# Loading the first left operands of the down projection ahead of their split, at the end of the up-projection loop

A Trainium2 kernel in Tile, reviewed for correctness before it was run.

## The reference

~~~python
import math
import jax, jax.numpy as jnp
from jax import lax
import numpy as np
D_MODEL = 1024
BATCH = 1
SEQ = 1024
DEPTH = 1
SSD_D_INNER = 1024
SSD_HEAD_DIM = 64
SSD_HEADS = SSD_D_INNER // SSD_HEAD_DIM
SSD_GROUPS = 2
SSD_D_STATE = 128
SSD_CONV = 4
SSD_CHUNK = 128
SSD_CONV_DIM = SSD_D_INNER + 2 * SSD_GROUPS * SSD_D_STATE
SSD_NORM_EPS = 1e-5
DA_HEADS = 8
DA_HEAD_DIM = 64
DA_WIDTH = DA_HEADS * 2 * DA_HEAD_DIM
ROPE_THETA = 500000.0
ROPE_DIM = DA_HEAD_DIM // 4
Q_BLOCK = 128
SUBLN_EPS = 1e-5
D_FF = 2816
FFN_CONV = 3
N_BRANCH = 2
NORM_EPS = 1e-6
IN_SPLITS = (
    SSD_D_INNER,
    SSD_D_INNER + SSD_CONV_DIM,
    SSD_D_INNER + SSD_CONV_DIM + SSD_HEADS,
    SSD_D_INNER + SSD_CONV_DIM + SSD_HEADS + DA_WIDTH,
    SSD_D_INNER + SSD_CONV_DIM + SSD_HEADS + 2 * DA_WIDTH,
    SSD_D_INNER + SSD_CONV_DIM + SSD_HEADS + 3 * DA_WIDTH,
)
IN_WIDTH = SSD_D_INNER + SSD_CONV_DIM + SSD_HEADS + 3 * DA_WIDTH + N_BRANCH * D_MODEL
kernel_name = 'hybrid_ssd_diffattn_gated_convffn'
def rms_norm(x, w, eps=NORM_EPS):
    xf = x.astype(jnp.float32)
    y = xf * lax.rsqrt(jnp.mean(xf * xf, axis=-1, keepdims=True) + eps)
    return (y * w.astype(jnp.float32)).astype(x.dtype)
def causal_dwconv(x, w, b):
    k, ch = w.shape
    y = lax.conv_general_dilated(x, w[:, None, :].astype(x.dtype), window_strides=(1,),
                                 padding=[(k - 1, 0)], dimension_numbers=('NWC', 'WIO', 'NWC'),
                                 feature_group_count=ch)
    return y + b.astype(x.dtype)
def rope_tables(seq):
    pos = jnp.arange(seq, dtype=jnp.float32)
    inv_freq = jnp.power(ROPE_THETA, -jnp.arange(0, ROPE_DIM, 2, dtype=jnp.float32) / ROPE_DIM)
    ang = pos[:, None] * inv_freq[None, :]
    return jnp.cos(ang), jnp.sin(ang)
def partial_rope(t, cos, sin):
    half = ROPE_DIM // 2
    r1 = t[..., :half].astype(jnp.float32)
    r2 = t[..., half:ROPE_DIM].astype(jnp.float32)
    cs, sn = cos[None, :, None, :], sin[None, :, None, :]
    rot = jnp.concatenate([r1 * cs - r2 * sn, r1 * sn + r2 * cs], axis=-1).astype(t.dtype)
    return jnp.concatenate([rot, t[..., ROPE_DIM:]], axis=-1)
def ssd_chunked(xs, dt, a, bm, cm):
    bsz, seq, nh, hp = xs.shape
    g, n = bm.shape[2], bm.shape[3]
    r = nh // g
    nc, l = seq // SSD_CHUNK, SSD_CHUNK
    xd = (xs.astype(jnp.float32) * dt[..., None]).reshape(bsz, nc, l, g, r, hp)
    la = (dt * a).reshape(bsz, nc, l, g, r)
    bc = bm.astype(jnp.float32).reshape(bsz, nc, l, g, n)
    cc = cm.astype(jnp.float32).reshape(bsz, nc, l, g, n)
    a_cum = jnp.cumsum(la, axis=2)
    seg = a_cum[:, :, :, None] - a_cum[:, :, None, :]
    causal = jnp.tril(jnp.ones((l, l), dtype=bool))[:, :, None, None]
    decay = jnp.exp(jnp.where(causal, seg, -jnp.inf))
    cb = jnp.einsum('bclgn,bcsgn->bclsg', cc, bc)
    y_diag = jnp.einsum('bclsgr,bcsgrp->bclgrp', cb[..., None] * decay, xd)
    decay_to_end = jnp.exp(a_cum[:, :, -1:] - a_cum)
    states = jnp.einsum('bclgn,bclgrp->bcgrpn', bc, xd * decay_to_end[..., None])
    chunk_decay = jnp.exp(a_cum[:, :, -1])
    def step(carry, inp):
        st, dec = inp
        return carry * dec[..., None, None] + st, carry
    init = jnp.zeros((bsz, g, r, hp, n), jnp.float32)
    _, prev = lax.scan(step, init, (jnp.swapaxes(states, 0, 1), jnp.swapaxes(chunk_decay, 0, 1)))
    prev = jnp.swapaxes(prev, 0, 1)
    y_off = jnp.einsum('bclgn,bcgrpn->bclgrp', cc, prev) * jnp.exp(a_cum)[..., None]
    return (y_diag + y_off).reshape(bsz, seq, nh, hp)
def ssd_branch(z, xbc, dt_raw, conv_w, conv_b, dt_bias, a_log, d_skip, norm_w):
    bsz, seq, _ = z.shape
    xbc = jax.nn.silu(causal_dwconv(xbc, conv_w, conv_b))
    xs, bm, cm = jnp.split(xbc, [SSD_D_INNER, SSD_D_INNER + SSD_GROUPS * SSD_D_STATE], axis=-1)
    xs = xs.reshape(bsz, seq, SSD_HEADS, SSD_HEAD_DIM)
    bm = bm.reshape(bsz, seq, SSD_GROUPS, SSD_D_STATE)
    cm = cm.reshape(bsz, seq, SSD_GROUPS, SSD_D_STATE)
    dt = jax.nn.softplus(dt_raw.astype(jnp.float32) + dt_bias.astype(jnp.float32))
    a = -jnp.exp(a_log.astype(jnp.float32))
    y = ssd_chunked(xs, dt, a, bm, cm)
    y = y + d_skip.astype(jnp.float32)[:, None] * xs.astype(jnp.float32)
    y = y.reshape(bsz, seq, SSD_D_INNER) * jax.nn.silu(z.astype(jnp.float32))
    yg = y.reshape(bsz, seq, SSD_GROUPS, SSD_D_INNER // SSD_GROUPS)
    yg = yg * lax.rsqrt(jnp.mean(yg * yg, axis=-1, keepdims=True) + SSD_NORM_EPS)
    return (yg.reshape(bsz, seq, SSD_D_INNER) * norm_w.astype(jnp.float32)).astype(z.dtype)
def diff_attention_branch(q, k, v, lq1, lk1, lq2, lk2, subln_w, cos, sin, lam_init):
    bsz, seq, _ = q.shape
    q = partial_rope(q.reshape(bsz, seq, 2 * DA_HEADS, DA_HEAD_DIM), cos, sin).transpose(0, 2, 1, 3)
    k = partial_rope(k.reshape(bsz, seq, 2 * DA_HEADS, DA_HEAD_DIM), cos, sin).transpose(0, 2, 1, 3)
    v = v.reshape(bsz, seq, DA_HEADS, 2 * DA_HEAD_DIM).transpose(0, 2, 1, 3)
    f32 = jnp.float32
    lam = (jnp.exp(jnp.sum(lq1.astype(f32) * lk1.astype(f32)))
           - jnp.exp(jnp.sum(lq2.astype(f32) * lk2.astype(f32))) + lam_init)
    scale = DA_HEAD_DIM ** -0.5
    outs = []
    for i in range(seq // Q_BLOCK):
        q0, q1 = i * Q_BLOCK, (i + 1) * Q_BLOCK
        s = jnp.einsum('bhqd,bhkd->bhqk', q[:, :, q0:q1], k[:, :, :q1]).astype(f32) * scale
        mask = jnp.arange(q1)[None, :] <= jnp.arange(q0, q1)[:, None]
        p = jax.nn.softmax(jnp.where(mask, s, -jnp.inf), axis=-1)
        p = p.reshape(bsz, DA_HEADS, 2, Q_BLOCK, q1)
        attn = (p[:, :, 0] - lam * p[:, :, 1]).astype(v.dtype)
        outs.append(jnp.einsum('bhqk,bhkd->bhqd', attn, v[:, :, :q1]))
    o = jnp.concatenate(outs, axis=2)
    o = rms_norm(o, subln_w, eps=SUBLN_EPS) * (1.0 - lam_init)
    return o.transpose(0, 2, 1, 3).reshape(bsz, seq, DA_WIDTH)
def setup_inputs(seed: int = 0) -> dict:
    key = jax.random.key(seed)
    ks = jax.random.split(key, 32)
    nrm = lambda k, shape, s: jax.random.normal(k, shape, jnp.float32) * s
    L = DEPTH
    dt0 = jnp.exp(jax.random.uniform(ks[7], (L, SSD_HEADS)) * (math.log(0.1) - math.log(0.001)) + math.log(0.001))
    return {
        'x': nrm(ks[0], (BATCH, SEQ, D_MODEL), 1.0),
        'c': nrm(ks[1], (BATCH, D_MODEL), 1.0),
        'w_ada': nrm(ks[2], (L, D_MODEL, 6 * D_MODEL), D_MODEL ** -0.5),
        'b_ada': nrm(ks[3], (L, 6 * D_MODEL), 0.02),
        'pre_norm1_w': 1.0 + nrm(ks[4], (L, D_MODEL), 0.05),
        'w_in': nrm(ks[5], (L, D_MODEL, IN_WIDTH), D_MODEL ** -0.5),
        'conv_ssd_w': nrm(ks[6], (L, SSD_CONV, SSD_CONV_DIM), SSD_CONV ** -0.5),
        'conv_ssd_b': nrm(ks[8], (L, SSD_CONV_DIM), 0.02),
        'dt_bias': dt0 + jnp.log(-jnp.expm1(-dt0)),
        'a_log': jnp.log(jax.random.uniform(ks[9], (L, SSD_HEADS), jnp.float32, 1.0, 16.0)),
        'd_skip': 1.0 + nrm(ks[10], (L, SSD_HEADS), 0.1),
        'ssd_norm_w': 1.0 + nrm(ks[11], (L, SSD_D_INNER), 0.05),
        'w_ssd_o': nrm(ks[12], (L, SSD_D_INNER, D_MODEL), SSD_D_INNER ** -0.5),
        'lambda_q1': nrm(ks[13], (L, DA_HEAD_DIM), 0.1),
        'lambda_k1': nrm(ks[14], (L, DA_HEAD_DIM), 0.1),
        'lambda_q2': nrm(ks[15], (L, DA_HEAD_DIM), 0.1),
        'lambda_k2': nrm(ks[16], (L, DA_HEAD_DIM), 0.1),
        'subln_w': 1.0 + nrm(ks[17], (L, 2 * DA_HEAD_DIM), 0.05),
        'w_attn_o': nrm(ks[18], (L, DA_WIDTH, D_MODEL), DA_WIDTH ** -0.5),
        'w_out': nrm(ks[19], (L, D_MODEL, D_MODEL), D_MODEL ** -0.5),
        'post_norm1_w': 1.0 + nrm(ks[20], (L, D_MODEL), 0.05),
        'pre_norm2_w': 1.0 + nrm(ks[21], (L, D_MODEL), 0.05),
        'w_up': nrm(ks[22], (L, D_MODEL, 2 * D_FF), D_MODEL ** -0.5),
        'conv_ffn_w': nrm(ks[23], (L, FFN_CONV, 2 * D_FF), FFN_CONV ** -0.5),
        'conv_ffn_b': nrm(ks[24], (L, 2 * D_FF), 0.02),
        'w_down': nrm(ks[25], (L, D_FF, D_MODEL), D_FF ** -0.5),
        'post_norm2_w': 1.0 + nrm(ks[26], (L, D_MODEL), 0.05),
    }
def reference(x, c, w_ada, b_ada, pre_norm1_w, w_in, conv_ssd_w, conv_ssd_b, dt_bias, a_log,
              d_skip, ssd_norm_w, w_ssd_o, lambda_q1, lambda_k1, lambda_q2, lambda_k2, subln_w,
              w_attn_o, w_out, post_norm1_w, pre_norm2_w, w_up, conv_ffn_w, conv_ffn_b, w_down,
              post_norm2_w):
    bsz, seq, _ = x.shape
    cos, sin = rope_tables(seq)
    for layer in range(DEPTH):
        lam_init = 0.8 - 0.6 * math.exp(-0.3 * layer)
        mod = jax.nn.silu(c) @ w_ada[layer] + b_ada[layer]
        sh1, sc1, g1, sh2, sc2, g2 = [m[:, None, :] for m in jnp.split(mod, 6, axis=-1)]
        h = rms_norm(x, pre_norm1_w[layer]) * (1.0 + sc1) + sh1
        proj = h @ w_in[layer]
        z, xbc, dt_raw, q, k, v, gates = jnp.split(proj, IN_SPLITS, axis=-1)
        y_ssd = ssd_branch(z, xbc, dt_raw, conv_ssd_w[layer], conv_ssd_b[layer], dt_bias[layer],
                           a_log[layer], d_skip[layer], ssd_norm_w[layer])
        y_att = diff_attention_branch(q, k, v, lambda_q1[layer], lambda_k1[layer], lambda_q2[layer],
                                      lambda_k2[layer], subln_w[layer], cos, sin, lam_init)
        gate_ssd, gate_att = jnp.split(jax.nn.sigmoid(gates), N_BRANCH, axis=-1)
        merged = gate_ssd * (y_ssd @ w_ssd_o[layer]) + gate_att * (y_att @ w_attn_o[layer])
        mix = merged @ w_out[layer]
        x = x + g1 * rms_norm(mix, post_norm1_w[layer])
        h2 = rms_norm(x, pre_norm2_w[layer]) * (1.0 + sc2) + sh2
        u = causal_dwconv(h2 @ w_up[layer], conv_ffn_w[layer], conv_ffn_b[layer])
        u_gate, u_val = jnp.split(u, 2, axis=-1)
        f = (jax.nn.gelu(u_gate, approximate=True) * u_val) @ w_down[layer]
        x = x + g2 * rms_norm(f, post_norm2_w[layer])
    return x
_drawn_inputs = setup_inputs
def setup_inputs(seed=0):
    import zlib
    import numpy as np
    out = dict(_drawn_inputs(seed))
    spreads = {}
    factors = {'conv_ssd_b': 7.216,
     'd_skip': 3.251,
     'lambda_q1': 5.786,
     'lambda_k1': 8.0,
     'lambda_q2': 5.696,
     'lambda_k2': 7.999,
     'subln_w': 3.504,
     'conv_ffn_b': 5.576}
    for name, (base, spread) in spreads.items():
        noise = np.random.default_rng([zlib.crc32(name.encode()), seed]).standard_normal(out[name].shape)
        drawn = base * np.exp(spread * noise) if base else spread * noise
        out[name] = __import__('jax').numpy.asarray(drawn.astype(out[name].dtype))
    for name, factor in factors.items():
        out[name] = (out[name] * factor).astype(out[name].dtype)
    return out
~~~

## The kernel before

This version passed the check below.

Parts that the change does not touch are left out, as marked.

~~~python
import math
from collections import deque
from contextlib import ExitStack
import numpy as np
import concourse.bass as bass
import concourse.tile as tile
from concourse import mybir
from concourse._compat import with_exitstack
F32 = mybir.dt.float32
F32R = mybir.dt.float32r
AF = mybir.ActivationFunctionType
ALU = mybir.AluOpType
AX = mybir.AxisListType
P = 128
D = 1024
S = 1024
HALF = 512
KD = D // P
NH = 16
NFF = 22
NSLOT = 43
LAM_INIT = 0.8 - 0.6 * math.exp(-0.3 * 0)
NEG = -1.0e30
V_B1S, V_B1C, V_PN1, V_CW, V_CB, V_SN, V_SUB, V_FW, V_FB = 0, 8, 16, 24, 72, 84, 92, 93, 225
V_BA, V_NM = 269, 301
V_DS = 333
NVEC = 341
R_DTB, R_AL, R_LAM = 0, 16, 32
NROW = 32 + 256
class Slots:
# ... lines 31 to 34 left out
    def get(self, name, dtype=F32, shape=(P, D)):
        k = self.free_list.pop(0)
        t = self.pool.tile(list(shape), dtype, tag=f"s{k}", name=name, bufs=1)
# ... lines 38 to 50 left out
def kernel_body(ctx: ExitStack, tc: tile.TileContext, a: dict, out: bass.AP, dbg=None):
    nc = tc.nc
    V, A, G, T, SP = nc.vector, nc.scalar, nc.gpsimd, nc.tensor, nc.sync
    cp = ctx.enter_context(tc.tile_pool(name="cp", bufs=1))
    wp = ctx.enter_context(tc.tile_pool(name="wp", bufs=1))
    sp = ctx.enter_context(tc.tile_pool(name="sp", bufs=1))
    pp = ctx.enter_context(tc.tile_pool(name="pp", bufs=1, space=bass.MemoryType.PSUM))
    dp = ctx.enter_context(tc.tile_pool(name="dp", bufs=1, space=bass.MemoryType.DRAM))
    SL = Slots(sp, NSLOT)
    def const(name, shape, dtype=F32):
        return cp.tile(shape, dtype, tag=name, name=name)
    pairs_of_banks = ExitStack()
    pmm = pairs_of_banks.enter_context(tc.tile_pool(name="pmm", bufs=1, space=bass.MemoryType.PSUM))
    def ps_mm(name):
        return pmm.tile([P, 2, HALF], F32, tag="mm", name=name, bufs=2)
    def ps_wa(name):
        return pp.tile([P, HALF], F32, tag="wa", name=name, bufs=2)
    def ps_wb(name):
        return pp.tile([P, HALF], F32, tag="wb", name=name, bufs=1)
    def ps_wc(name):
        return pp.tile([P, HALF], F32, tag="wc", name=name, bufs=1)
# ... lines 72 to 74 left out
    def load_block(ap, name):
        raw = wp.tile([P, KD, P], F32, tag="wraw", name=f"{name}_raw", bufs=3)
        SP.dma_start(raw.rearrange("p k c -> p (k c)"), ap)
        hi = wp.tile([P, KD, P], F32R, tag="whi", name=f"{name}_hi", bufs=4)
        lo = wp.tile([P, KD, P], F32R, tag="wlo", name=f"{name}_lo", bufs=4)
        split(hi, lo, raw)
        return hi, lo
    def load_moving(src, k0, nk, c0, w, name):
        raw = wp.tile([P, nk, w], F32, tag="wraw", name=f"{name}_raw", bufs=3)
        SP.dma_start(raw, src[k0 * P : (k0 + nk) * P, c0 : c0 + w].rearrange("(k p) c -> p k c", p=P))
        hi = wp.tile([P, nk, w], F32R, tag="whi", name=f"{name}_hi", bufs=4)
        lo = wp.tile([P, nk, w], F32R, tag="wlo", name=f"{name}_lo", bufs=4)
# ... lines 87 to 98 left out
    def dump(name, ap):
        if dbg is not None and name in dbg:
            SP.dma_start(dbg[name], ap)
    ident = const("ident", [P, P])
# ... lines 103 to 116 left out
    NADA = 8
# ... lines 118 to 122 left out
    KH = KD // 2
# ... lines 124 to 180 left out
    NF = len(firsts)
    raw0 = [wp.tile([P, KD, P], F32, tag="wraw", name=f"wf{b}_raw", bufs=3) for b in range(3)] + [raw3]
    w0 = [[wp.tile([P, KD, P], F32R, tag=f"w{n}", name=f"wf{b}_{n}", bufs=4) for n in ("hi", "lo")] for b in range(NF)]
# ... lines 184 to 201 left out
    def gate_load(j):
        gw[j] = wp.tile([P, KD, P], F32, tag="wraw", name=f"wgs{j}_raw", bufs=3)
        SP.dma_start(gw[j].rearrange("p k c -> p (k c)"), a["w_gate"][j])
    EN = mybir.EngineType
# ... lines 206 to 340 left out
    HX = {"b11": [hT[k][0] for k in range(KH)], "b21": [hT[k + KH][0] for k in range(KH)], "b22": [hT[k + KH][1] for k in range(KH)]}
# ... lines 342 to 349 left out
    zd = dp.tile([P, 8, KD, P], F32, tag="zd", name="zd")
    rsd = dp.tile([16, P], F32, tag="rsd", name="rsd")
    vd = [dp.tile([P, D], F32, tag=f"vd{i}", name=f"vd{i}") for i in range(8)]
    yd = dp.tile([P, KD, S], F32, tag="yd", name="yd")
    gsd = [dp.tile([P, S], F32, tag=f"gsd{j}", name=f"gsd{j}") for j in range(8)]
    gad = [dp.tile([P, S], F32, tag=f"gad{j}", name=f"gad{j}") for j in range(8)]
    msd = [dp.tile([P, S], F32, tag=f"msd{j}", name=f"msd{j}") for j in range(8)]
    atd = [dp.tile([P, S], F32, tag=f"atd{j}", name=f"atd{j}") for j in range(8)]
    x1d = [dp.tile([P, D], F32, tag=f"x1d{i}", name=f"x1d{i}") for i in range(8)]
    KF = NFF // 2
    gld = {n: dp.tile([P, KF, HALF], F32, tag=f"gld_{n}", name=f"gld_{n}") for n in ("a11", "a12", "a22")}
    gld |= {n: dp.tile([P, KF, 2, HALF], F32, tag=f"gld_{n}", name=f"gld_{n}") for n in ("s12", "s34")}
    wtd = {n: dp.tile([P, KF, 2, HALF], F32, tag=f"wtd_{n}", name=f"wtd_{n}") for n in ("12", "34")}
    qd = [dp.tile([P, S], F32, tag=f"qd{m}", name=f"qd{m}") for m in range(NH)]
    khd = [dp.tile([64, S], F32, tag=f"khd{m}", name=f"khd{m}") for m in range(NH)]
    kld = [dp.tile([64, S], F32, tag=f"kld{m}", name=f"kld{m}") for m in range(NH)]
    crowd = dp.tile([1, D], F32, tag="crowd", name="crowd")
    rowd = [dp.tile([1, D], F32, tag=f"rowd{i}", name=f"rowd{i}") for i in range(4)]
    xcd = dp.tile([P, 8, KD, P], F32, tag="xcd", name="xcd")
    h12d = [dp.tile([P, S], F32, tag=f"h12d{k}", name=f"h12d{k}") for k in range(KH)]
    def store_qk(kind, b, hi, lo):
# ... lines 371 to 374 left out
        else:
            r = 0
            while r < P:
                m, d0 = divmod((b - 2) * P + r, 48)
                n = min(48 - d0, P - r)
                pieces.append((m, 16 + d0, r, n))
                r += n
# ... lines 382 to 392 left out
    ZB = {"a11": (0, 0), "a12": (1, 0), "a21": (0, 1), "a22": (1, 1)}
    za, zw = {}, {}
    def fetch_z(n, kp, t=None):
        za[n, kp] = wp.tile([P, 2, HALF], F32, tag="wraw", name=f"wz{n}_{kp}_raw", bufs=3) if t is None else t
        r, c = ZB[n]
        SP.dma_start(za[n, kp], a["w_z"][KH * P * r + 2 * kp * P : KH * P * r + (2 * kp + 2) * P, c * HALF : (c + 1) * HALF].rearrange("(k p) c -> p k c", p=P))
    ZL = ("a11", "a12", "s2", "s1", "s3", "s4", "a22")
    def z_high(p, kp):
        zw[p, kp] = [wp.tile([P, 2, HALF], F32R, tag=f"w{n}", name=f"wz{p}_{kp}_{n}", bufs=4) for n in ("hi", "lo")]
# ... lines 402 to 409 left out
    def x_load():
        if not x_loads:
            return
        n, m = x_loads.pop(0)
        kind, i, j = pairs[m]
        src = {"gs": ("w_gate", "w_gate"), "xbc": ("w_xbc", "w_xbc"), "qk": ("w_q", "w_k")}[kind]["fv".index(n)]
        t = xw[n, m] = wp.tile([P, 2, KH, P], F32, tag="wraw", name=f"xw{n}{m}", bufs=3)
# ... lines 417 to 425 left out
    def x_split(m, p):
        i = 7 * m + p
        t = xhl[m, p] = wp.tile([P, 2, KH, P], F32R, tag=("whi", "wlo")[i % 2], name=f"xw{m}_{order[p][0]}", bufs=4)
        A.activation(t[:, 0], x_left(m, p), AF.Copy)
        V.tensor_tensor(t[:, 1], x_left(m, p), t[:, 0].bitcast(F32), op=ALU.subtract)
    def x_sum(m, i):
        if m >= len(pairs):
            return
        (a11, a12), (a21, a22) = [[xw[n, m][:, h] for h in range(2)] for n in "fv"]
        (s2, s1), (s3, s4) = [[t[:, h] for h in range(2)] for t in sab]
        o, x_, y_, op = ((s1, a21, a22, ALU.add), (s2, s1, a11, ALU.subtract), (s3, a11, a21, ALU.subtract), (s4, a12, s2, ALU.subtract))[i]
        V.tensor_tensor(o, x_, y_, op=op)
    def x_ahead(m, p):
# ... lines 439 to 443 left out
    def x_mms(m, p):
# ... lines 445 to 447 left out
        for k in range(KH):
            wh, wl = t[:, 0, k, :], t[:, 1, k, :]
            xh_, xl_ = HX[n][k][:, 0, :], HX[n][k][:, 1, :]
            T.matmul(o, wh, xh_, start=(k == 0 and first), stop=False, skip_group_check=not first)
            T.matmul(o, wh, xl_, start=False, stop=False, skip_group_check=not first)
            T.matmul(o, wl, xh_, start=False, stop=(k == KH - 1), skip_group_check=not first)
    n_ada, n_ald, ada0 = 0, 0, 0
    ada_of = {}
# ... lines 456 to 458 left out
    def ada_load():
        nonlocal n_ald
        if n_ald < 32:
            ada_of[n_ald] = adas[(n_ald - ada0) % len(adas)]
            SP.dma_start(ada_of[n_ald], a["w_ada2"][n_ald])
            n_ald += 1
    def ada_sum(load=True, in_place=False):
        nonlocal n_ada
        r, k = divmod(n_ada, KD)
        t = ada_of.pop(n_ada)
        V.scalar_tensor_tensor(t if in_place else prod2, t, 1.0, srow2, op0=ALU.mult, op1=ALU.mult, accum_out=mcol[:, r, k : k + 1])
        n_ada += 1
# ... lines 471 to 510 left out
    acd = dp.tile([2 * 8, D], F32, tag="acd", name="acd")
    aexp = const("aexp", [P, NH])
    CH = 8 * NH
    f = lambda t: t.rearrange("p c h -> p (c h)")
    def decays_a():
        t0 = f(sp0_)
        t1 = sp1_
        x_ = f(dtc)
        V.scalar_tensor_tensor(t0, x_, -1.0, x_, op0=ALU.mult, op1=ALU.min)
        yield
        A.activation(t0, t0, AF.Exp)
# ... lines 522 to 561 left out
    with tc.manual_schedule(engines={EN.PE, EN.DVE, EN.Activation, EN.SP}):
# ... lines 563 to 570 left out
        def gate_split(j):
            hi, lo = [wp.tile([P, KD, P], F32R, tag=f"w{n}", name=f"wgs{j}_{n}", bufs=4) for n in ("hi", "lo")]
# ... lines 573 to 661 left out
        pmx = singles.enter_context(tc.tile_pool(name="pmx", bufs=1, space=bass.MemoryType.PSUM))
        def ps_x(i, name):
            return pmx.tile([P, HALF], F32, tag=f"x{i}", name=name, bufs=1)
        for m, (kind, *_) in enumerate(pairs):
# ... lines 666 to 671 left out
            for p in range(7):
# ... lines 673 to 717 left out
                else:
                    V.tensor_tensor(cg[:, HALF:], bank["Y"], ev_[:, 1, :], op=ALU.add)
                    x_sum(m + 1, 1)
                    x_ahead(m, 9)
                for st in steps_at[before].get(p, ()):
                    post(m - 1, st)
                if m == 0 and p == 2:
                    SL.put(*r21, *r22)
# ... lines 726 to 766 left out
    KSO = 4
    def down_load(t, k, i):
        r0 = (k + KF * i) * P
        SP.dma_start(t[i].rearrange("p h c -> p (h c)"), a["w_down"][r0 : r0 + P, :])
    def down_sum(t, k, n, q):
# ... lines 772 to 779 left out
    def run_bg(n):
        for _ in range(min(n, len(bg))):
            tag, f_ = bg.popleft()
            f_()
            finished.add(tag)
    def need(tag):
        while tag not in finished:
            run_bg(1)
    wv = {}
    def fetch_v(vh, kp, raw=None):
        raw = raw if raw is not None else wp.tile([P, 2, HALF], F32, tag="wraw", name=f"wv{vh}_{kp}_raw", bufs=3)
        SP.dma_start(raw, a["w_v"][2 * kp * P : (2 * kp + 2) * P, vh * HALF : (vh + 1) * HALF].rearrange("(k p) c -> p k c", p=P))
        return raw
    def split_v(vh, kp, raw, home=None):
        hi, lo = home or [wp.tile([P, 2, HALF], F32R, tag=f"w{n}", name=f"wv{vh}_{kp}_{n}", bufs=4) for n in ("hi", "lo")]
# ... lines 795 to 819 left out
    RH = NH // 2
# ... lines 821 to 838 left out
    with tc.manual_schedule(engines={EN.PE, EN.DVE, EN.Activation, EN.SP}):
# ... lines 840 to 846 left out
        def z_mms(p, q):
# ... lines 848 to 850 left out
            for k in range(KH):
                wh, wl = [t[:, k % 2, csl] for t in zw[p, k // 2]]
                xh_, xl_ = HX[n][k][:, 0, :], HX[n][k][:, 1, :]
                T.matmul(o, wh, xh_, start=(k == 0 and first), stop=False, skip_group_check=not first)
                T.matmul(o, wh, xl_, start=False, stop=False, skip_group_check=not first)
                T.matmul(o, wl, xh_, start=False, stop=(k == KH - 1), skip_group_check=not first)
        def z_sum(n, kp):
            a11, a12, a21, a22 = [za.get((x_, kp)) for x_ in ("a11", "a12", "a21", "a22")]
            if n == "s3":
                za[n, kp] = a11
                V.tensor_tensor(a11, a11, a21, op=ALU.subtract)
            elif n == "s1":
                za[n, kp] = a21
                V.tensor_tensor(a21, a21, a22, op=ALU.add)
            elif n == "s2":
                za[n, kp] = tmp
                V.tensor_tensor(tmp, a22, a11, op=ALU.subtract)
# ... lines 868 to 877 left out
        for p in range(7):
            if p in (1, 3):
                zY = z_banks(p)
            for n, q in enumerate((3, 0, 1, 2) if p == 6 else range(4)):
                z_mms(p, q)
                if p == 0:
                    if n < 2:
                        split_z(1, n)
                    for st in (2 * n, 2 * n + 1):
                        post(last_pair, st)
                    if n == 1:
                        ada_row(0)
# ... lines 890 to 895 left out
                elif p == 1:
                    A.copy(e_of(e0, q), zX[q])
                    if n < 2:
                        z_sum("s2", n)
                        z_high(2, n)
                        z_sum("s1", n)
                        z_low(2, n)
                        z_sum("s4", n)
# ... lines 904 to 907 left out
                elif p == 2:
# ... lines 909 to 914 left out
                    if q == 3:
                        SL.put(*HX["t2"], za["s1", 0], za["s1", 1])
                        e1 = [SL.get(f"ze1{i}", F32, (P, 2, HALF)) for i in range(2)]
                        srow2, adas, ada0 = SL.get("srow2"), [SL.get(f"adas{i}") for i in range(3)], n_ada
# ... lines 919 to 988 left out
    pmm = pairs_of_banks.enter_context(tc.tile_pool(name="pmm2", bufs=1, space=bass.MemoryType.PSUM))
    BT, CT = [xbcT[8], xbcT[9]], [xbcT[10], xbcT[11]]
    vev = SL.get("vev", F32, (P, 2, HALF))
    GW = HALF
# ... lines 993 to 1004 left out
    def v_stream():
        for vh in range(2):
            for i in range(8):
# ... lines 1008 to 1010 left out
                for k in range(KD):
# ... lines 1012 to 1017 left out
                    if k % 2 == 0 and ((vh == 0 and i == 7 and k > 0) or (vh == 1 and i == 0 and k < 4)):
                        if v_low:
                            v_low.pop()()
                            if k == 4 and vh == 0:
                                v_raw.append(fetch_v(1, 3))
                        if v_raw:
                            v_low.append(split_v(1, (k // 2 - 1) % 4, v_raw.pop(0)))
                    if k < KD - 1:
                        yield
# ... lines 1027 to 1121 left out
    def fetch_seq(n):
        if n < len(seq):
            kind, b = seq[n]
            seq_w[n] = wp.tile([P, KD, P], F32, tag="wraw", name=f"{kind}{b}_raw", bufs=3)
# ... lines 1126 to 1202 left out
    def split_seq(n):
        if n < len(seq) - 1:
            raw = seq_w[n]
            seq_w[n] = [wp.tile([P, KD, P], F32R, tag=f"w{x_}", name=f"{seq[n][0]}{seq[n][1]}_{x_}", bufs=4) for x_ in ("hi", "lo")]
            split(*seq_w[n], raw)
    def rope(kind, b, ps, ks=()):
# ... lines 1209 to 1214 left out
        V.tensor_tensor(qf, qf, sw, op=ALU.add)
        if ks is not None:
            rope_parts(ks)
    def rope_parts(ks):
# ... lines 1219 to 1224 left out
    with tc.manual_schedule(engines={EN.PE, EN.DVE, EN.Activation, EN.SP}):
        split_seq(0)
        old = None
        for n in range(4):
# ... lines 1229 to 1231 left out
            for half in range(2):
                block_half(ps[:, half, :], seq_w[n], hT, half)
                if half == 0:
                    split_seq(n + 1)
                    if n > 0:
                        fetch_seq(n + 3)
                    if old is not None:
                        rope(*old, turns_in_rope.get(n, ()))
                if (n, half) == (0, 1):
# ... lines 1241 to 1243 left out
                for k in turns.get((n, half), ()):
                    split_y(k, min(n, 1))
                    if n == 0 and k % 2 == 1:
                        load_y(1, k // 2)
# ... lines 1248 to 1258 left out
                elif (n, half) == (3, 0):
                    SL.put(*yr)
                    rsr = [SL.get(f"rsr{g}") for g in range(2)]
                    for g in range(2):
                        SP.dma_start(rsr[g], rsd[8 * g : 8 * g + 8].rearrange("c t -> (c t)")[None].broadcast_to([P, S]))
                if half == 0 and old is not None:
                    store_qk(*old[:2], hi, lo)
            if n == 0:
# ... lines 1267 to 1341 left out
    def fetch(n):
        if n < len(blocks):
            kind, j = blocks[n]
            raws[n] = wp.tile([P, KD, P], F32, tag="wraw", name=f"{kind}{j}_raw", bufs=3)
            SP.dma_start(raws[n].rearrange("p k c -> p (k c)"), a["w_gate"][8 + j] if kind == "ga" else a[kind][j])
    def split_later(n):
        if n >= len(blocks):
            return
        kind, j = blocks[n]
        raw = raws.pop(n)
        hi = wp.tile([P, KD, P], F32R, tag="whi", name=f"{kind}{j}_hi", bufs=4)
        lo = wp.tile([P, KD, P], F32R, tag="wlo", name=f"{kind}{j}_lo", bufs=4)
# ... lines 1354 to 1366 left out
    def dense_stream():
        splits[0], raws[1] = seq_w[12], seq_w[13]
        finished.add(("w", 0))
        for n, (kind, j) in enumerate(blocks):
            fetch(n + 2)
            need(("w", n))
            split_later(n + 1)
            w = splits.pop(n)
            for half in range(2):
                ps = ps_wa(f"{kind}p{j}_{half}")
# ... lines 1377 to 1411 left out
    def scores(t, behind=None):
# ... lines 1413 to 1418 left out
        def mms(sc, s):
            for n0 in range(0, L, HALF):
                n1 = min(L, n0 + HALF)
                T.matmul(sc[:, n0:n1], qs_[s][:, tsl], ks_[s][:, n0:n1], start=True, stop=False)
                T.matmul(sc[:, n0:n1], qs_[s][:, tsl], kl[s][:, n0:n1], start=False, stop=True)
        if L <= HALF:
            sc = ps_mm(f"sc{j}_{i}")
            for s in range(2):
                mms(sc[:, s, :], s)
            if behind is not None:
                behind()
            V.tensor_tensor(sc[:, :, dsl], sc[:, :, dsl], maskneg[:, None, :].broadcast_to([P, 2, P]), op=ALU.add)
# ... lines 1431 to 1439 left out
        else:
            scs = [sc.rearrange("p h t -> p (h t)")[:, :L] for sc in scs]
            for s in range(2):
                mms(scs[s], s)
        if behind is not None:
            behind()
        for s in range(2):
# ... lines 1447 to 1467 left out
    def transposes(t, k0):
        j, i = items[t]
        nk = min(4, i + 1 - k0)
        ptr = ps_wb(f"at{j}_{i}_{k0}")
        at = aTs[0][:, (k0 // 4 + i) % 2]
        for k in range(nk):
            T.transpose(ptr[:, k * P : (k + 1) * P], pt_[i % 2][0][:, (k0 + k) * P : (k0 + k + 1) * P], ident)
        A.copy(at[:, :nk].rearrange("p k q -> p (k q)"), ptr[:, : nk * P])
        return at, nk
    po_of = {}
    def values(t, k0, at, nk):
        j, i = items[t]
        grp, qi = divmod(i, 4)
        if qi == 0 and k0 == 0:
            po_of[j, grp] = ps_wc(f"o{j}_{grp}").rearrange("p (q d) -> p q d", d=P)
        for k in range(nk):
            kt = k0 + k
            T.matmul(po_of[j, grp][:, qi, :], at[:, k, :], vt[j % 2][:, kt, :], start=(kt == 0), stop=(kt == i))
# ... lines 1486 to 1517 left out
    def att_in():
        nonlocal n_in
        if n_in < len(parts):
            k, half = parts[n_in]
            SP.dma_start(stg[n_in // 2 % 2][:, n_in % 2, :], atd[k][:, half * HALF : (half + 1) * HALF])
            n_in += 1
    def att_split():
        nonlocal n_att
        if n_att < len(parts):
            k, half = parts[n_att]
            st = stg[n_att // 2 % 2][:, n_att % 2, :]
            oT[k][half] = new_hl(f"oT{k}_{half}")
            split(oT[k][half][:, 0, :], oT[k][half][:, 1, :], st)
            n_att += 1
            att_in()
    raw_ao, w_ao = {}, {}
    def fetch_ao(j):
        if j < KD:
            raw_ao[j] = wp.tile([P, KD, P], F32, tag="wraw", name=f"wao{j}_raw", bufs=3)
            SP.dma_start(raw_ao[j].rearrange("p k c -> p (k c)"), a["w_attn_o"][j])
    def split_ao(j):
        if j < KD:
            hi, lo = w_ao[j] = [wp.tile([P, KD, P], F32R, tag=f"w{n}", name=f"wao{j}_{n}", bufs=4) for n in ("hi", "lo")]
            split(hi, lo, raw_ao.pop(j))
    NFIRST, NLAST = 20, 20
    nfill = sum(2 * KD for _ in blocks) - NFIRST - NLAST
# ... lines 1544 to 1546 left out
    with tc.manual_schedule(engines={EN.PE, EN.DVE, EN.Activation, EN.Pool}):
# ... lines 1548 to 1554 left out
        def finish_item():
            if held:
                item = held.pop()
                values(*item)
                emitted["values"] += 1
# ... lines 1560 to 1562 left out
        def finish_group():
            nonlocal pend
            if done_group:
                pend = done_group.pop()
                norm_o(*pend)
        for t, (j, i) in enumerate(items):
# ... lines 1569 to 1591 left out
            else:
                held.append((t, 0, *x[0]))
            turn_out = i % 4 == 2 and pend is not None
            early = 2 if turn_out and j == 7 else 0
            fill(early)
# ... lines 1597 to 1601 left out
            if turn_out:
                pend = None
            if not nxt:
                finish_item()
                finish_group()
# ... lines 1607 to 1643 left out
        wo = [[None] * 4 for _ in range(2)]
        fbs = [h * KF + k for k in range(KF) for h in range(2)]
        wsd = [[dp.tile([P, 2, HALF], F32, tag=f"wsd{m}_{i}", name=f"wsd{m}_{i}") for i in range(2)] for m in range(3)]
        def early_load(m):
# ... lines 1648 to 1673 left out
        for j in range(KD):
            w = w_ao.pop(j)
            ps = ps_mm(f"ao{j}")
            SP.dma_start(gth, gad[j])
# ... lines 1678 to 1723 left out
    pm = ctx.enter_context(tc.tile_pool(name="pm", bufs=1, space=bass.MemoryType.PSUM))
    def ps_m(i, name):
        return pm.tile([P, HALF], F32, tag=f"m{i}", name=name, bufs=1)
    HB = {n: [None] * KH for n in ("b11", "b21", "t2", "t1", "t3", "b22", "t4")}
    order = (("b11", "X"), ("b21", "Z"), ("t2", "X"), ("t1", "Y"), ("t3", "X"), ("b22", "Y"), ("t4", "X"))
    NPAIR = len(fbs)
# ... lines 1730 to 1734 left out
    def w_load(n=1):
        nonlocal n_load
        for _ in range(n):
            if n_load == len(loads):
# ... lines 1739 to 1741 left out
            t = wt[kind, m] = wp.tile([P, 2, KH, P], F32, tag="wraw", name=f"wu{kind}{m}", bufs=3)
# ... lines 1743 to 1760 left out
    def w_high(m, p):
        nonlocal n_hl
        i = n_hl % 10
        n_hl += 1
        name = f"wu{m}_{order[p][0]}"
        if i < 2:
            t = sp.tile([P, 2, KH, P], F32R, tag=f"s{SL.of[id(hls[i])][0]}", name=name, bufs=1)
        else:
            t = wp.tile([P, 2, KH, P], F32R, tag=("whi", "wlo")[i % 2], name=name, bufs=4)
# ... lines 1770 to 1777 left out
    def w_sum(m, i):
        if m >= NPAIR:
            return
        (a11, a12), (a21, a22) = [[wt[n, m][:, h] for h in range(2)] for n in "fv"]
        (s2, s1), (s3, s4) = [[t[:, h] for h in range(2)] for t in sab]
        o, x_, y_, op = ((s1, a21, a22, ALU.add), (s2, s1, a11, ALU.subtract), (s3, a11, a21, ALU.subtract), (s4, a12, s2, ALU.subtract))[i]
        V.tensor_tensor(o, x_, y_, op=op)
    def up_mms(m, p, ks=range(KH), end=KH - 1):
# ... lines 1786 to 1788 left out
        for k in ks:
            wh, wl = t[:, 0, k, :], t[:, 1, k, :]
            xh_, xl_ = HB[n][k][:, 0, :], HB[n][k][:, 1, :]
            T.matmul(out_, wh, xh_, start=(k == 0 and first), stop=False, skip_group_check=not first)
            T.matmul(out_, wh, xl_, start=False, stop=False, skip_group_check=not first)
            T.matmul(out_, wl, xh_, start=False, stop=(k == end), skip_group_check=not first)
    def up_banks(m, x_, z_):
        banks[m] = {"X": ps_m(x_, f"upx{m}"), "Z": ps_m(z_, f"upz{m}")}
    def up_conv(m, step):
# ... lines 1798 to 1810 left out
        V.tensor_tensor(g_, g_, uv, op=ALU.mult)
        k = fb % KF
        if fb < KF:
            SP.dma_start(gld["a11"][:, k, :], g_[:, :HALF])
        else:
            SP.dma_start(gld["a12"][:, k, :], g_[:, :HALF])
            SP.dma_start(gld["a22"][:, k, :], g_[:, HALF:])
    def up_gsum(m, i):
        k = fbs[m] % KF
        (l11, l21), (l12, l22) = [(t[:, :HALF], t[:, HALF:]) for t in ug]
        s1, s2, s3, s4 = gsum[0][:, 0, :], gsum[0][:, 1, :], gsum[1][:, 0, :], gsum[1][:, 1, :]
        o, x_, y_, op = ((s1, l21, l22, ALU.add), (s2, s1, l11, ALU.subtract), (s3, l11, l21, ALU.subtract), (s4, l12, s2, ALU.subtract))[i]
        V.tensor_tensor(o, x_, y_, op=op)
        if i % 2:
            SP.dma_start(gld[("s12", "s34")[i // 2]][:, k, :, :], gsum[i // 2])
    xr = [SL.get(f"xr{i}") for i in range(4)]
    tms = [SL.get(f"tm{i}") for i in range(2)]
# ... lines 1828 to 1831 left out
    wdr = [[SL.get(f"wdm{k}{i}", F32, (P, 2, HALF)) for i in range(2)] for k in range(3)]
    dn_todo = [(k, n) for k in range(KSO, KF) for n in range(4)]
    def dn_step(count):
        for _ in range(min(count, len(dn_todo))):
            k, n = dn_todo.pop(0)
            t = wdr[k % 3]
            down_sum(t, k, n, G)
            if n > 1 and k + 3 < KF:
                down_load(t, k + 3, n - 2)
            elif n == 3:
# ... lines 1842 to 1912 left out
    with tc.manual_schedule(engines={EN.PE, EN.DVE, EN.Activation, EN.Pool}):
        k0, k1 = range(KH), range(KH, KD)
        units = list(range(KD))
        for i in range(8):
# ... lines 1917 to 1940 left out
            for n, (ch, ks) in enumerate(((0, k0), (0, k1), (1, k0), (1, k1))):
                mix_mms(i, ch, ks)
                if n == 0:
                    lows = [first_half(units.pop(0))] if i == 5 else []
                    mix_end(i - 1)
                    if i == 5:
# ... lines 1947 to 1959 left out
                if i == 4 and n == 3:
                    first = first_half(units.pop(0))
                if units and (i == 6 or (i == 5 and n > 0)):
                    first_half(units.pop(0))()
                if i == 6 and n == 2:
                    SL.put(*xr[:4])
# ... lines 1966 to 2068 left out
        for p in range(2):
            w_split(2, p)
        up_banks(2, 1, 3)
        up_mms(2, 0)
        up_mms(2, 1)
        for m in range(2):
            w_high(m, 6)
        for k in range(KH):
            V.tensor_tensor(part(hb2, k), part(hb2, k), part(tbs, k), op=ALU.subtract)
        SL.put(*c22, *hb1, *tbs)
        for k in range(KH):
            HB["t4"][k] = new_hl(f"t4_{k}")
        for k in range(KH):
            high("t4", k, hb2)
        A.copy(ev_of(2, 0), banks[2]["X"])
        for m in range(2):
            w_low(m, 6)
        w_load(2)
        for k in range(KH):
            low("t4", k, hb2)
        for m in range(2):
            up_mms(m, 6)
        for m in range(2):
            V.tensor_tensor(cgv[m][0][:, HALF:], banks[m]["Y"], ev_of(m, 1), op=ALU.add)
        SL.put(*hb2)
        w_split(2, 2)
        for m in range(2):
            A.copy(cgv[m][1][:, :HALF], banks[m]["X"])
        w_split(2, 3)
        w_load()
        w_split(2, 4)
        sab = [SL.get(f"sab{i}", F32, (P, 2, KH, P)) for i in range(2)]
        ug = [SL.get(f"ug{i}") for i in range(2)]
        uv = SL.get("uv")
        gsum = [SL.get(f"gsum{i}", F32, (P, 2, HALF)) for i in range(2)]
        KP = (KF + 1) // 2
        gop = [[None] * KP for _ in range(2)]
        downs = (("a11", "b11", "X"), ("a12", "b21", "Y"), ("s2", "t2", "X"), ("s1", "t1", "Y"), ("s3", "t3", "X"), ("s4", "b22", "Y"), ("a22", "t4", "X"))
        n_st = 0
        def left_part(p, kp):
            nonlocal n_st
            if p >= len(downs):
                return
            nk = min(2, KF - 2 * kp)
            st = gst[n_st % 2]
            n_st += 1
            if gop[p % 2][kp] is None:
                gop[p % 2][kp] = [SL.get(f"g{p % 2}_{kp}_{n}", F32R, (P, 2, HALF)) for n in ("hi", "lo")]
            hi, lo = gop[p % 2][kp]
            n = downs[p][0]
            src = gld[n] if n[0] == "a" else gld["s12" if n in ("s1", "s2") else "s34"][:, :, 1 - int(n[1]) % 2, :]
            SP.dma_start(st[:, :nk], src[:, 2 * kp : 2 * kp + nk, :])
            split(hi[:, :nk], lo[:, :nk], st[:, :nk])
        def right_part(p, kp):
            n = downs[p][1]
            nk = min(2, KF - 2 * kp)
            if n[0] == "b":
                r, c = int(n[1]) - 1, int(n[2]) - 1
                return load_moving(a["w_down"], r * KF + 2 * kp, nk, c * HALF, HALF, f"wd{n}_{kp}")
            raw = wp.tile([P, 2, HALF], F32, tag="wraw", name=f"wd{n}_{kp}_raw", bufs=3)
            i = int(n[1]) - 1
            SP.dma_start(raw[:, :nk], wtd[("12", "34")[i // 2]][:, 2 * kp : 2 * kp + nk, i % 2, :])
            hi = wp.tile([P, 2, HALF], F32R, tag="whi", name=f"wd{n}_{kp}_hi", bufs=4)
            lo = wp.tile([P, 2, HALF], F32R, tag="wlo", name=f"wd{n}_{kp}_lo", bufs=4)
            split(hi[:, :nk], lo[:, :nk], raw[:, :nk])
            return hi, lo
        def down_mms(p, kp, q):
            rn, bk = downs[p][1:]
            more = rn in ("t2", "t3", "t4", "b22")
            o = dbank[bk][q]
            tsl = slice(q * P, (q + 1) * P)
            gh, gl = gop[p % 2][kp]
            for kk in range(min(2, KF - 2 * kp)):
                k = 2 * kp + kk
                wh, wl = wd[kp][0][:, kk, :], wd[kp][1][:, kk, :]
                T.matmul(o, gh[:, kk, tsl], wh, start=(k == 0 and not more), stop=False, skip_group_check=more)
                T.matmul(o, gh[:, kk, tsl], wl, start=False, stop=False, skip_group_check=more)
                T.matmul(o, gl[:, kk, tsl], wh, start=False, stop=(k == KF - 1), skip_group_check=more)
        wd = {}
        def w_ahead(m, p):
            m, p = m + p // 7, p % 7
            if m < NPAIR:
                w_split(m, p)
                if m == 2:
                    w_load(p in (5, 6))
                else:
                    w_load(p in (4, 6))
        convs = {(m, p): [(up_conv, m - 1, p)] for m in range(8, NPAIR) for p in range(5)}
        for m in range(8, NPAIR, 2):
            for i in range(4):
                convs.setdefault((m + (i == 3), (4 + i) % 7), []).append((up_gsum, m - 1, i))
# ... lines 2160 to 2169 left out
        for m in range(2, NPAIR):
# ... lines 2171 to 2174 left out
            for p in range(2 if m == 2 else 0, 7):
                if p == 3:
                    bank["Y"] = ps_wa(f"upy{m}")
                up_mms(m, p)
                todo = convs.get((m, p), [])
                if p == 0:
                    w_sum(m, 3)
                    w_ahead(m, 3)
                    A.copy(cgv[(m - 1) % 2][1][:, :HALF], banks[m - 1]["X"])
                elif p == 1:
                    A.copy(ev_of(m, 0), bank["X"])
                    if m > 2:
                        w_sum(m, 2)
                        w_ahead(m, 4)
                elif p == 2:
                    if m == 2:
                        up_conv(0, 0)
                        up_conv(0, 1)
                    V.tensor_tensor(cg[:, :HALF], bank["Z"], ev_of(m, 0), op=ALU.add)
                    w_ahead(m, 5)
                elif p == 3:
                    A.copy(ev_of(m, 1), bank["X"])
                    w_ahead(m, 6)
                elif p == 4:
                    A.copy(ev_of(m, 0), bank["Y"])
                    w_ahead(m, 7)
                elif p == 5:
                    V.tensor_tensor(cv[:, HALF:], bank["X"], ev_of(m, 0), op=ALU.add)
                    w_sum(m + 1, 0)
                    w_ahead(m, 8)
                else:
                    V.tensor_tensor(cg[:, HALF:], bank["Y"], ev_of(m, 1), op=ALU.add)
                    w_sum(m + 1, 1)
                    w_ahead(m, 9)
                for f_, *x_ in todo:
                    f_(*x_)
                if m == NPAIR - 1:
                    SL.put(*HB[order[p][0]])
                    if p == 3:
                        SL.put(*sab)
                        gst = [SL.get_last(f"gst{i}", F32, (P, 2, HALF)) for i in range(2)]
                    if p in (4, 6):
                        left_part(0, p // 2 - 2)
                    elif p == 5:
                        wd[0] = right_part(0, 0)
        SL.put(*hls)
        dbank = {"X": [ps_wa("dx0"), ps_wa("dx1"), ps_wb("dx2"), ps_wc("dx3")], "Y": [ps_m(i, f"dy{i}") for i in range(4)]}
        m = NPAIR - 1
        A.copy(cgv[m % 2][1][:, :HALF], banks[m]["X"])
        rest = [[(up_conv, m, i)] for i in range(4)] + [[(up_conv, m, 4), (up_gsum, m, 0)], [(up_gsum, m, i) for i in range(1, 4)]]
        for kp in range(KP):
            for q in range(4):
                down_mms(0, kp, q)
                if q == 0 and kp + 1 < KP:
                    wd[kp + 1] = right_part(0, kp + 1)
                elif q == 1 and kp + 2 < KP:
                    left_part(0, kp + 2)
                elif q == 2:
                    if kp < KP - 1:
                        left_part(1, kp)
                    for f_, *x_ in rest[kp]:
                        f_(*x_)
        left_part(1, KP - 1)
    es = [SL.get(f"es{i}", F32, (P, 2, HALF)) for i in range(4)]
    SL.put(*cgv[0], *cgv[1], *evs, *ug, uv, *gsum)
    g2r = SL.get("g2r")
    fo = [SL.get(f"fo{i}") for i in range(8)]
    x1r = [SL.get(f"x1r{i}") for i in range(4)]
    ssf = const("ssf", [P, 8, 2])
    rsf = const("rsf", [P, 8])
    SP.dma_start(g2r, rowd[3].broadcast_to([P, D]))
    def finish(i, ch, src, junk):
        csl = slice(ch * HALF, (ch + 1) * HALF)
        o = fo[i][:, csl]
        A.activation(junk, src, AF.Square, scale=1.0 / 32, accum_out=ssf[:, i, ch : ch + 1])
        if i < 4 or ch == 1:
            V.tensor_tensor(o, src, g2r[:, csl], op=ALU.mult)
    def write_out(i, src=None):
        r_ = rsf[:, i : i + 1]
        V.scalar_tensor_tensor(r_, ssf[:, i, 0:1], 1e-6, ssf[:, i, 1:2], op0=ALU.add, op1=ALU.add)
        G.tensor_tensor(r_, r_, nhalf[:, 0:1], op=ALU.pow)
        if src is None:
            V.scalar_tensor_tensor(fo[i], fo[i], r_, x1r[i % 4], op0=ALU.mult, op1=ALU.add)
            SP.dma_start(out[i * P : (i + 1) * P, :], fo[i])
            return
# ... lines 2260 to 2265 left out
    ahead = None
    for p, (ln, rn, bk) in enumerate(downs):
        bank = dbank[bk]
        last = p == len(downs) - 1
        if p > 0:
            wd = {} if ahead is None else {0: ahead}
# ... lines 2272 to 2274 left out
            for kp, q in sched:
                if kp not in wd:
                    wd[kp] = right_part(p, kp)
                if kp not in left_done:
                    left_done.add(kp)
                    if kp == KP - 2 and not last:
                        ahead = right_part(p + 1, 0)
                    left_part(p + 1, kp)
                down_mms(p, kp, q)
        for q in range(4):
# ... lines 2285 to 2303 left out
def host_arrays(i):
# ... lines 2305 to 2325 left out
    ropc = np.tile(np.concatenate([cs, cs]), (8, 1))
    rops = np.tile(np.concatenate([-sn, sn]), (8, 1))
# ... lines 2328 to 2353 left out
def kernel(**inputs):
# ... lines 2355 to 2358 left out
    aps = {n[3:]: nc.dram_tensor(n, v.shape, mybir.dt.from_np(v.dtype), kind="ExternalInput").ap() for n, v in arrays.items()}
    out = nc.dram_tensor("out_0_dram", (1024, 1024), F32, kind="ExternalOutput").ap()
# ... lines 2361 to 2365 left out
~~~

## The change

The left operands of the down projection come back from DRAM into two staging tiles, `gst`, and are then split into high and low float32r parts. The change separates the load, now `left_load`, from the split, which stays in `left_part`. During the last up-projection block the first two loads are issued at products 3 and 4 and their splits are emitted at products 5 and 6. The DMA latency is then hidden behind matmuls, and ScalarE and VectorE do not wait for the data. Every other call of `left_part` finds nothing in `asked` and loads on the spot as before.

~~~diff
--- before.py
+++ after.py
@@ -2104,21 +2104,26 @@
         KP = (KF + 1) // 2
         gop = [[None] * KP for _ in range(2)]
         downs = (("a11", "b11", "X"), ("a12", "b21", "Y"), ("s2", "t2", "X"), ("s1", "t1", "Y"), ("s3", "t3", "X"), ("s4", "b22", "Y"), ("a22", "t4", "X"))
         n_st = 0
+        asked = {}
+        def left_load(p, kp):
+            nonlocal n_st
+            st = asked[p, kp] = gst[n_st % 2]
+            n_st += 1
+            n, nk = downs[p][0], min(2, KF - 2 * kp)
+            src = gld[n] if n[0] == "a" else gld["s12" if n in ("s1", "s2") else "s34"][:, :, 1 - int(n[1]) % 2, :]
+            SP.dma_start(st[:, :nk], src[:, 2 * kp : 2 * kp + nk, :])
         def left_part(p, kp):
-            nonlocal n_st
             if p >= len(downs):
                 return
             nk = min(2, KF - 2 * kp)
-            st = gst[n_st % 2]
-            n_st += 1
+            if (p, kp) not in asked:
+                left_load(p, kp)
+            st = asked.pop((p, kp))
             if gop[p % 2][kp] is None:
                 gop[p % 2][kp] = [SL.get(f"g{p % 2}_{kp}_{n}", F32R, (P, 2, HALF)) for n in ("hi", "lo")]
             hi, lo = gop[p % 2][kp]
-            n = downs[p][0]
-            src = gld[n] if n[0] == "a" else gld["s12" if n in ("s1", "s2") else "s34"][:, :, 1 - int(n[1]) % 2, :]
-            SP.dma_start(st[:, :nk], src[:, 2 * kp : 2 * kp + nk, :])
             split(hi[:, :nk], lo[:, :nk], st[:, :nk])
         def right_part(p, kp):
             n = downs[p][1]
             nk = min(2, KF - 2 * kp)
@@ -2212,12 +2217,15 @@
                     SL.put(*HB[order[p][0]])
                     if p == 3:
                         SL.put(*sab)
                         gst = [SL.get_last(f"gst{i}", F32, (P, 2, HALF)) for i in range(2)]
-                    if p in (4, 6):
-                        left_part(0, p // 2 - 2)
+                    if p in (3, 4):
+                        left_load(0, p - 3)
                     elif p == 5:
+                        left_part(0, 0)
                         wd[0] = right_part(0, 0)
+                    elif p == 6:
+                        left_part(0, 1)
         SL.put(*hls)
         dbank = {"X": [ps_wa("dx0"), ps_wa("dx1"), ps_wb("dx2"), ps_wc("dx3")], "Y": [ps_m(i, f"dy{i}") for i in range(4)]}
         m = NPAIR - 1
         A.copy(cgv[m % 2][1][:, :HALF], banks[m]["X"])
~~~

## The check

The check is the build for the chip, then a run in the instruction-level simulator with its race detector on. The run must end, and the outputs must be finite and agree with the reference within bounds. The ways it can end:

A. it passes
B. a data race: two accesses to the same memory (SBUF, PSUM or DRAM) that nothing orders, a PSUM bank conflict among them
C. a semaphore race: a wait that different increments can meet, or an increment or clear that is not ordered with a wait and can change what the wait sees
D. deadlock or hang: instructions wait on each other for ever, whether the build finds the cycle, the simulator stops, or the run times out
E. NaN or inf turns up in an output or on the way
F. wrong values: finite, but they differ from the reference by more than the check allows
G. a read of memory that was never written or still holds another tile's data, or an access out of bounds
H. the build refuses the kernel: no space, an operand or instruction that the hardware rules do not allow, or a check of the builder such as low-precision accumulation
I. the chip stops the program with an error

## The review, before the run

**Staging tiles `gst`.** This is the first risk, because there are only two and loads now run ahead of splits.
- The load sequence is (0,0) to `gst[0]`, (0,1) to `gst[1]`, then (0,2) to `gst[0]`, (1,0) to `gst[1]`, and so on. `n_st` advances only in `left_load`, so this is the same sequence as before.
- At most two loads are outstanding: (0,0) from p == 3 and (0,1) from p == 4. Their splits are traced at p == 5 and p == 6.
- The third load, `left_part(0, kp + 2)` with kp = 0, is traced after both splits. Tile sees the split of (0,0) as an earlier reader of `gst[0]` and orders the DMA behind it.
- `asked.pop((p, kp))` returns the tile that was loaded for that pair. No key is requested twice.

**Slots under `gst`.** `SL.put(*sab)` and `get_last` run at p == 3, and the first DMA is now traced in that same step.
- The accesses to `sab` in block 21 are `w_sum(m, 3)` at p == 0, `w_sum(m, 2)` at p == 1, and the splits of s1, s3 and s4 through `w_ahead(m, 3..5)` at p = 0..2.
- `w_ahead(m, 6)` splits a22, and `w_ahead(m, 7)` onward reaches block 22 and does nothing. `w_sum(m + 1, …)` returns at once.
- All `sab` accesses therefore precede the put in the trace, and the slot release orders the DMA behind them. The sizes agree: 2·4·128 = 2·512 = 1024 words.

**Slots for `gop`.** The first `SL.get` pair moves from p == 4 to p == 5.
- By p == 4 the free list already holds the slots of b11, b21, t2 and t1, at least 16.
- `get` pops the front and the visible `put` pattern appends, so the extra b22 slots do not change which two come out. No other `SL.get` is visible in those steps.
- Slot assignment, and the order of first writes per tag, therefore stay as they were.

**DRAM source `gld["a11"]`.** The two loads read k = 0..1 and k = 2..3, stored by blocks 0, 2, 4 and 6.
- The `convs` table for m ≥ 8 handles block m − 1, so these stores come many blocks earlier.
- The one store that changes place relative to a load is `up_conv(20, 4)`, traced at p == 4. It writes k = 10, which is disjoint from k = 0..1.
- If dependencies were tracked for the whole tile, the store would only wait for a load whose prerequisites are all earlier.
- The Trainium skill's DMA page says two DMAs on one queue are not ordered by the queue. Here Tile tracks the DRAM tile and supplies the semaphore wait.

**Deadlock.** SP is outside `manual_schedule`, while PE, DVE, Activation and Pool keep code order.
- For their data and slots the early DMAs wait only on `sab` accesses from p ≤ 2 and on old `gld` stores.
- ScalarE and VectorE reach the (0,0) split at p == 5, after everything those DMAs need. No edge points backward.
- `wraw`, `whi` and `wlo` traffic keeps its order, since `right_part(0, 0)` stays at p == 5 and `left_part` uses none of those tags.

**PE and PSUM.** No matmul, bank or start flag moves. `down_mms(0, 0, q)` still follows the split of `gop[0][0]`.

**Python scoping.** `n_st` is declared `nonlocal` in the function that changes it. `gst` is assigned before the first call. The `p >= len(downs)` guard still runs before any load that `left_part` makes.

**Shapes and numerics.** For kp = 5, `nk` is 1 in both functions, so the split reads only what was loaded. The arithmetic is unchanged.

The place that deserves the least trust is the DMA into the freed `sab` slots at p == 3. It now follows the put directly and relies on the omitted `w_split` and `Slots` code. The visible calls still put every reader before it.

Chances: A 95%, B 1%, C 0.5%, D 1.5%, E 0.3%, F 0.5%, G 0.5%, H 0.5%, I 0.2%.

Forecast: A.

## The result

The version passed the check. It also gave the right result on a Trainium2 chip.

## An earlier try

An earlier version of this change gave wrong values:

~~~text
output 0 (1, 1024, 1024): relative error 6.489e-02 (under 2e-2 is asked for); farthest at (0, 875, 148): 0.3321687579154968 for 2.5272016525268555
~~~

From that version to this one:

~~~diff
--- before.py
+++ after.py
@@ -2205,21 +2205,18 @@
                     w_ahead(m, 7)
                 elif p == 5:
                     V.tensor_tensor(cv[:, HALF:], bank["X"], ev_of(m, 0), op=ALU.add)
                     w_sum(m + 1, 0)
                     w_ahead(m, 8)
                 else:
                     V.tensor_tensor(cg[:, HALF:], bank["Y"], ev_of(m, 1), op=ALU.add)
                     w_sum(m + 1, 1)
                     w_ahead(m, 9)
-                if m == 2 and p == 4:
-                    convs[m, 5] = todo + convs.get((m, 5), [])
-                    continue
                 for f_, *x_ in todo:
                     f_(*x_)
                 if m == NPAIR - 1:
                     SL.put(*HB[order[p][0]])
                     if p == 3:
                         SL.put(*sab)
                         gst = [SL.get_last(f"gst{i}", F32, (P, 2, HALF)) for i in range(2)]
                     if p in (3, 4):
                         left_load(0, p - 3)
~~~

## Which parts matter

Each of these was run through the same check:

- the change without its part at lines 2118 to 2120 (from `n = downs[p][0]`) of the kernel before: passed the check

## Why

**The two loads that moved.** `left_load` draws `gst[n_st % 2]` and is the only place that advances `n_st`. The sequence of tiles is therefore the old one: (0,0) in `gst[0]`, (0,1) in `gst[1]`, (0,2) in `gst[0]`, (1,0) in `gst[1]`. At most two loads are outstanding, from p == 3 and p == 4. Both splits are traced at p == 5 and p == 6, before `left_part(0, kp + 2)` asks for `gst[0]` again. Tile makes that DMA wait for the earlier split.

A third load ahead would break this. Traced before the split of (0,0), it would put the k = 4..5 data into `gst[0]`, and the split would take finite data of the wrong k. That would be wrong values with no race (not run).

**The slots under `gst`.** `gst` takes slots by `get_last` right after `SL.put(*sab)`, and the first DMA now follows in the same step. By the visible calls, the last sums and splits that touch `sab` are traced at p = 0 to 2 of the last block, so the release of the slots orders the DMA behind them. Later `w_sum(m + 1, ...)` calls return at `if m >= NPAIR`. A load traced ahead of the `gst = [...]` line would fail while the kernel is traced, because `gst` would have no value yet (not run).

**The DRAM source.** The early loads read k = 0..3 of `gld["a11"]`. The store traced nearest to them, `up_conv(20, 4)`, has fb = 10 and writes k = 10. Tile tracks the DRAM tile, so the stores of k = 0..3, traced earlier, are waited for.

**The run with a part left out.** With the three old lines kept in `left_part`, every operand is loaded a second time into the same tile just before its split. That passed, since the second load brings the same bytes. It shows that the early DMAs disturb nothing else that the check sees. It does not test the early data, which is overwritten. The full version, in which the split uses only the early data, tests that.

**The earlier try.** It already had the same early loads. The only difference is that in block 2 the work listed for p == 4 was put in front of the list for p == 5, with `continue`. `todo` is emitted after the branch of its step. At p == 5 that branch contains `V.tensor_tensor(cv[:, HALF:], bank["X"], ev_of(m, 0), op=ALU.add)`, so the deferred work came after this write.

The buffers alternate by `cgv[m % 2]`, so block 2 writes the pair that held block 0. The same branch chain shows the rule being kept for the gate half: `up_conv(0, 0)` and `up_conv(0, 1)` are emitted at p == 2 just before `cg[:, :HALF]` is written. If the deferred list held a later step of `up_conv(0, ...)` that reads the value half, it read block 2's product in place of block 0's.

Tile would then have ordered the read behind the write, as the code stated it, which fits a failure in values and not a race. The farthest error, row 875, lies in the second half of the tokens, which fits `cv[:, HALF:]`.

**What is not settled.** The entries of `convs` for block 2 and most of `up_conv` are left out, so which step read the overwritten half is an inference. The runs show only that removing the deferral cured the values. Whether the early loads save time is not shown.

## On a chip

The result states that this version also gave the right result on a Trainium2 chip, so correctness there is open only beyond the run reported; speed on the chip is not shown. The Trainium skill's page on DMA says that only a completed semaphore count tells that data has landed, so the early loads rest on the waits that Tile places, not on the distance between load and split.

## The review in hindsight

The forecast of A was right. The deciding steps were the count of outstanding loads against the two `gst` tiles ("At most two loads are outstanding") and the check that every `sab` access is traced before `SL.put(*sab)`. The run with the old lines kept agrees with the second point, since the early DMAs were present there and harmed nothing. The full version agrees with the first.

Two supports were weaker than they were written. "the visible `put` pattern appends" is not visible: the body of `put` is left out, so the claim that the same slots come out for `gop` was assumed. It was not needed, because Tile orders the use of whichever free slot is taken.

"these stores come many blocks earlier" was drawn from the table for m ≥ 8, which starts with block 7. The steps for blocks 0 to 6, apart from `up_conv(0, 0)` and `up_conv(0, 1)`, are scheduled in lines left out. The conclusion stood, but the quoted line gives it only indirectly.

## What to carry to other kernels

When a load is moved ahead of its use, count the loads outstanding against the staging tiles, and check that the tile about to be reused has its last reader earlier in the code. When work is moved later instead, look for a write to an alternating buffer that it now crosses. The framework keeps the order that the code states between accesses to the same tile that conflict, so a read moved behind an overwrite can give finite wrong values and no race, as the earlier try's result suggests. A run that repeats a load before use cannot vouch for the early copy; a run without the repeat tests it.
